# A change to a kernel

A Trainium2 kernel in Tile. Each change is traced through the code before it is run; then its result is given, and at the end why.

## The inputs

From the reference program:

~~~python
D_MODEL = 1024
BATCH = 1
SEQ = 1024
DEPTH = 1
DEC_BATCH = 8
DEC_SEQ = 4
PAST_LEN = 8192
PAGE_SIZE = 128
D_MIX = 2 * D_MODEL
POOL_WIDTH = D_MIX // 4
POOL_WINDOWS = (2, 4, 8, 16)
POOL_GROUPS = len(POOL_WINDOWS)
POOL_GDIM = POOL_WIDTH // POOL_GROUPS
POOL_BUF = max(POOL_WINDOWS) - 1
SSD_WIDTH = D_MIX // 2
SSD_HEAD_DIM = 64
SSD_HEADS = SSD_WIDTH // SSD_HEAD_DIM
SSD_GROUPS = 2
SSD_HPG = SSD_HEADS // SSD_GROUPS
SSD_STATE = 128
SSD_CHUNK = 128
SSD_GN = SSD_GROUPS * SSD_STATE
SSD_CONV_DIM = SSD_WIDTH + 2 * SSD_GN
CONV_WIDTH = 4
LRU_WIDTH = D_MIX // 4
LRU_HEADS = 8
LRU_HDIM = LRU_WIDTH // LRU_HEADS
LRU_C = 8.0
N_MEM = 256
MEM_HEADS = 4
MEM_HDIM = D_MODEL // MEM_HEADS
D_FF = -(-8 * D_MODEL // (3 * 256)) * 256
EPS = 1e-6
OFF_POOL = 0
OFF_Z = OFF_POOL + POOL_WIDTH
OFF_XBC = OFF_Z + SSD_WIDTH
OFF_DT = OFF_XBC + SSD_CONV_DIM
OFF_GATE = OFF_DT + SSD_HEADS
OFF_LRU = OFF_GATE + LRU_WIDTH
N_IN = OFF_LRU + LRU_WIDTH
F32 = jnp.float32
~~~

The reference program's inputs, by name, type and shape:

~~~text
x_prompt: float32 [1, 1024, 1024]
x_sample: float32 [8, 4, 1024]
mem_prompt: float32 [1, 256, 1024]
state_pool: float32 [1, 8, 15, 512]
state_ssd_conv: float32 [1, 8, 3, 1536]
state_ssd: float32 [1, 8, 16, 64, 128]
state_lru_conv: float32 [1, 8, 3, 512]
state_lru: float32 [1, 8, 512]
cache_mem_k: float32 [1, 8, 256, 4, 256]
cache_mem_v: float32 [1, 8, 256, 4, 256]
norm_mix: float32 [1, 1024]
w_in: float32 [1, 1024, 4112]
pool_w: float32 [1, 4, 128, 128]
pool_scale: float32 [1, 512]
ssd_conv_w: float32 [1, 4, 1536]
ssd_conv_b: float32 [1, 1536]
ssd_dt_bias: float32 [1, 16]
ssd_a_log: float32 [1, 16]
ssd_d: float32 [1, 16]
ssd_norm: float32 [1, 1024]
lru_conv_w: float32 [1, 4, 512]
lru_conv_b: float32 [1, 512]
lru_wa: float32 [1, 8, 64, 64]
lru_ba: float32 [1, 8, 64]
lru_wx: float32 [1, 8, 64, 64]
lru_bx: float32 [1, 8, 64]
lru_lambda: float32 [1, 512]
w_out: float32 [1, 2048, 1024]
norm_mem: float32 [1, 1024]
w_mem_q: float32 [1, 1024, 1024]
w_mem_k: float32 [1, 1024, 1024]
w_mem_v: float32 [1, 1024, 1024]
w_mem_o: float32 [1, 1024, 1024]
norm_ffn: float32 [1, 1024]
w_ffn_gate: float32 [1, 1024, 2816]
w_ffn_up: float32 [1, 1024, 2816]
w_ffn_down: float32 [1, 2816, 1024]
norm_final: float32 [1024]
~~~

## The kernel

This version passes the check below. Parts that the changes do not touch are left out, as marked.

~~~python
import heapq
import itertools
from contextlib import ExitStack
import concourse.bass as bass
import concourse.tile as tile
from concourse import mybir
from concourse._compat import with_exitstack
F32 = mybir.dt.float32
F32R = mybir.dt.float32r
AF = mybir.ActivationFunctionType
OP = mybir.AluOpType
PSUM = bass.MemoryType.PSUM
P = 128
SEQ, NB, NS = 1024, 8, 4
ST = NB * NS
T = SEQ + ST
CW = 352
NCH = 3
LASTP = SEQ - 2 * CW
DM = 1024
KD = DM // P
FF = 2816
FT = FF // P
NG, GK = 3, 3
F0 = NG * GK * 2
NB8 = ("B11", "B12", "B21", "B22", "T1", "T2", "T3", "T4")
LAST = ((0, 384), (384, 768), (768, T))
POOL_WINDOWS = (2, 4, 8, 16)
EPS = 1e-6
NCK = SEQ // P
CY = 15 + CW
TH = T // 2
HB = TH // 2
def _offsets():
    widths = dict(conv=16 * 5, pscale=4, gmix=8, gmem=8, gffn=8, gfin=8, gssd=8, dskip=8, alog=16, dtb=16,
                  lba=4, lbx=4, lam=4, lh0=32, sconv=288, lconv=96, icnt=64)
    out, at = {}, 0
    for k, w in widths.items():
        out[k] = (at, at + w)
        at += w
    return out, at
COFF, NCONST = _offsets()
MOFF = dict(tri=(0, 128), ident=(128, 256), tris=(256, 352), blk=(352, 448), bsel=(448, 456))
NMASK = 456
# ... lines 45 to 48 left out
NSMALL = _at
@with_exitstack
def hybrid_step(ctx, tc, xT, memT, consts_d, masks_d, wbd_d, poolw_d, spool_d, w_kv, w_xbc, w_dt, w_lg, w_pool, w_z, h0_d,
# ... lines 52 to 55 left out
    cp = ctx.enter_context(tc.tile_pool(name="cp", bufs=1))
    wp = ctx.enter_context(tc.tile_pool(name="wp", bufs=2))
    sl = ctx.enter_context(tc.tile_pool(name="sl", bufs=28))
    ps_ = ExitStack()
    ps = ps_.enter_context(tc.tile_pool(name="ps", bufs=4, space=PSUM))
    dr = ctx.enter_context(tc.tile_pool(name="dr", bufs=1, space=bass.MemoryType.DRAM))
    cnt = [0]
    sm_bufs = 5
    def nm(s):
        cnt[0] += 1
        return f"{s}{cnt[0]}"
    def slot(dt=F32, name="s"):
        return sl.tile([P, T], dt, tag="slot", name=nm(name))
    now, queue = [0], []
    def spawn(gen):
        step(gen)
    def step(gen):
        n = next(gen, None)
        if n is not None:
            heapq.heappush(queue, (now[0] + n, next(order), gen))
    def tick():
        now[0] += 1
        while queue and queue[0][0] <= now[0]:
            step(heapq.heappop(queue)[2])
    def drain():
        while queue:
            tick()
    order = itertools.count()
    def mmps():
        return ps.tile([P, CW], F32, tag="mm", name=nm("mm"), bufs=3)
    def smps(shape=(P, 512), name="sm"):
        return ps.tile(list(shape), F32, tag="sm", name=nm(name), bufs=sm_bufs)
    def load_split(src, n, second):
        hi = wp.tile([P, n], F32R, tag="whi", name=nm("whi"), bufs=2, padded_shape=[P, 1024])
        lo = wp.tile([P, n], F32R, tag="wlo", name=nm("wlo"), bufs=2, padded_shape=[P, 1024])
        split_into(src, n, hi, lo, second)
        return hi, lo
    def split_into(src, n, hi, lo, second=nc.vector):
        for a in range(0, n, 512):
            b = min(a + 512, n)
            raw = wp.tile([P, b - a], F32, tag="wraw", name=nm("wraw"), bufs=3, padded_shape=[P, 512])
            nc.sync.dma_start(raw, src[:, a:b])
            nc.scalar.activation(hi[:, a:b], raw, AF.Copy)
            (second if a else nc.vector).tensor_tensor(lo[:, a:b], raw, hi[:, a:b].bitcast(F32), op=OP.subtract)
    def strips():
        lists = [(w_xbc[m], DM) for m in (8, 10, 0, 1, 2, 3, 9, 11, 4, 5, 6, 7)]
        lists += [(w_pool[g], DM) for g in range(4)]
        lists += [(w_lg[4 * j + t], DM) for t in range(4) for j in range(2)]
        lists += [(w_z[m], DM) for m in range(8)]
        mixers = len(lists)
        lists += [(w_out2[m], DM) for m in range(8)] + [(w_out1[m], DM) for m in range(8)]
        lists += [(w_q[m], DM) for m in range(8)]
        lists += [(w_o[0, m], 512) for m in range(8)]
        yield from one_ahead(lists, mixers)
    def one_ahead(lists, mixers=0):
        ahead = None
        for i, (s, n) in enumerate(lists):
            w, ahead = ahead, load_split(s, n, nc.gpsimd if i < mixers else nc.vector)
            if w is not None:
                yield w
        yield ahead
    weights = strips()
    def unit(out, w, xs, cols, kk):
        whi, wlo = w
        for k in range(kk):
            a, b = k * P, k * P + P
            xh, xl = xs[k]
            nc.tensor.matmul(out, whi[:, a:b], xh[:, cols], start=k == 0, stop=False)
            nc.tensor.matmul(out, whi[:, a:b], xl[:, cols], start=False, stop=False)
            nc.tensor.matmul(out, wlo[:, a:b], xh[:, cols], start=False, stop=k == kk - 1)
            if k == kk // 2 - 1:
                tick()
        tick()
    def ch(c):
        return slice(c * CW, (c + 1) * CW)
    cst = cp.tile([P, NCONST], F32, name="cst")
    msk = cp.tile([P, NMASK], F32, name="msk")
    ones = cp.tile([P, P], F32, name="ones")
    nc.vector.memset(ones, 1.0)
    def cc(name, i=None, n=1):
        a, b = COFF[name]
        return cst[:, a:b] if i is None else cst[:, a + i:a + i + n]
    def mk(name):
        a, b = MOFF[name]
        return msk[:, a:b]
    ident = mk("ident")
    tri = mk("tri")
    tris = mk("tris")[:ST]
    sp = ctx.enter_context(tc.tile_pool(name="sp", bufs=2))
    def newton(r, v, q):
        nc.scalar.activation(q, v, AF.Sqrt)
        nc.vector.reciprocal(r, q)
        nc.vector.tensor_tensor(q, r, r, op=OP.mult)
        nc.vector.tensor_tensor(q, q, v, op=OP.mult)
        nc.vector.tensor_scalar(q, q, -0.5, 1.5, op0=OP.mult, op1=OP.add)
        nc.vector.tensor_tensor(r, r, q, op=OP.mult)
    ready = [True] * NCH
    def rstd(c, acc, rbc, n0=0, n1=2):
        ready[c] = False
        yield n0
        pv = smps(name="pv")
        w = (P, P, CW - 2 * P)
        for t in range(3):
            nc.tensor.matmul(pv[:w[t], t:t + 1], acc[:, t * P:t * P + w[t]], ones[:, :1], start=True, stop=True)
        v = sp.tile([P, 3], F32, tag="nv", name=nm("nv"))
        r = sp.tile([P, 3], F32, tag="nr", name=nm("nr"))
        q = sp.tile([P, 3], F32, tag="nq", name=nm("nq"))
        nc.gpsimd.memset(v, 1.0)
        nc.vector.tensor_scalar(v[:, :2], pv[:, :2], 1.0 / DM, EPS, op0=OP.mult, op1=OP.add)
        nc.vector.tensor_scalar(v[:w[2], 2:], pv[:w[2], 2:3], 1.0 / DM, EPS, op0=OP.mult, op1=OP.add)
        newton(r, v, q)
        yield n1
        pb = smps(name="pb")
        for t in range(3):
            nc.tensor.transpose(pb[:, t * P:t * P + w[t]], r[:w[t], t:t + 1].to_broadcast([w[t], P]), ident[:w[t], :w[t]])
        nc.scalar.activation(rbc[:, ch(c)], pb[:, :CW], AF.Copy)
        ready[c] = True
    def scaled(c, fn):
        while not ready[c]:
            yield 1
        fn()
    def square_into(acc, src, first, tmp, eng=nc.gpsimd):
        if first:
            nc.scalar.activation(acc, src, AF.Square)
        else:
            nc.scalar.activation(tmp, src, AF.Square)
            eng.tensor_tensor(acc, acc, tmp, op=OP.add)
    def upair(hi, lo, src, gname, m, cols):
        nc.scalar.activation(hi[:, cols], src, AF.Copy, scale=cc(gname, m))
        nc.vector.scalar_tensor_tensor(lo[:, cols], src, cc(gname, m), hi[:, cols].bitcast(F32), op0=OP.mult, op1=OP.subtract)
    ya_dram = dr.tile([P, 8, T], F32, name="ya_dram")
    acs_dram = dr.tile([P, P], F32, name="acs_dram")
    h_dram = dr.tile([P, 8, T], F32, name="h_dram")
    hid_dram = dr.tile([P, FT // 2, 8, TH], F32, name="hid_dram")
    mx_ = ExitStack()
    tp = mx_.enter_context(tc.tile_pool(name="tp", bufs=2))
    sd = mx_.enter_context(tc.tile_pool(name="sd", bufs=1))
    outs = sd.tile([P, NSMALL], F32, name="outs")
    def so(name):
        a, b = SOFF[name]
        return outs[:, a:b]
    def token_rstd(acc, r, v, q):
        pv = smps(name="pv")
        for t in range(9):
            n = min(P, T - t * P)
            nc.tensor.matmul(pv[:n, t:t + 1], acc[:, t * P:t * P + n], ones[:, :1], start=True, stop=True)
        nc.gpsimd.memset(v, 1.0)
        nc.vector.tensor_scalar(v[:, :8], pv[:, :8], 1.0 / DM, EPS, op0=OP.mult, op1=OP.add)
        nc.vector.tensor_scalar(v[:ST, 8:], pv[:ST, 8:9], 1.0 / DM, EPS, op0=OP.mult, op1=OP.add)
        newton(r, v, q)
    kv_order = ExitStack()
    kv_order.enter_context(tc.manual_schedule(engines={mybir.EngineType.Activation, mybir.EngineType.DVE}))
    mhi = [slot(F32R, "mhi")[:, :DM].rearrange("p (k m) -> p k m", k=4) for _ in range(2)]
    mlo = [slot(F32R, "mlo")[:, :DM].rearrange("p (k m) -> p k m", k=4) for _ in range(2)]
    mr = [slot(name="mraw")[:, :DM].rearrange("p (k m) -> p k m", k=4) for _ in range(2)]
    raws = [slot(name="kvw")[:, :DM] for _ in range(6)]
    kvw = {}
    def issue(i, a=0, b=DM):
        nc.sync.dma_start(raws[i % 6][:, a:b], w_kv[i][:, a:b])
    def split(i, part=(0, DM)):
        if part[0] == 0:
            kvw[i] = slot(F32R, "kvh")[:, :DM], slot(F32R, "kvl")[:, :DM]
        b = slice(*part)
        hi, lo = (t[:, b] for t in kvw[i])
        nc.scalar.activation(hi, raws[i % 6][:, b], AF.Copy)
        nc.vector.tensor_tensor(lo, raws[i % 6][:, b], hi.bitcast(F32), op=OP.subtract)
    mem3 = memT.rearrange("(k p) m -> p k m", p=P)
    def load_mem(j, a, b):
        nc.sync.dma_start(mr[j][:, a:b], mem3[:, 4 * j + a:4 * j + b, :])
    def split_mem(j, a, b):
        for k in range(a, b, 2):
            e = min(k + 2, b)
            nc.scalar.activation(mhi[j][:, k:e], mr[j][:, k:e], AF.Copy)
            nc.vector.tensor_tensor(mlo[j][:, k:e], mr[j][:, k:e], mhi[j][:, k:e].bitcast(F32), op=OP.subtract)
    load_mem(0, 0, 1)
    issue(0, 0, P)
    load_mem(0, 1, 2)
    issue(0, P, 512)
    load_mem(0, 2, 4)
    issue(0, 512, DM)
    load_mem(1, 0, 4)
    split_mem(0, 0, 1)
    split(0, (0, P))
    split_mem(0, 1, 2)
    split(0, (P, 512))
    split_mem(0, 2, 4)
    split(0, (512, DM))
    split_mem(1, 0, 4)
    mpairs = [(mhi[k // 4][:, k % 4, :], mlo[k // 4][:, k % 4, :]) for k in range(KD)]
    for i in range(1, 5):
        issue(i)
    u = []
    rb0 = slot(name="rbc")
    acc = slot(name="acc")
    xs = []
    def rstd_all():
        yield 0
        t9 = tp.tile([P, 27], F32, tag="cy", name="t9", bufs=5, padded_shape=[P, CY])
        r, v, q = t9[:, :9], t9[:, 9:18], t9[:, 18:]
        token_rstd(acc, r, v, q)
        yield 1
        for a in range(0, 9, 4):
            pb = smps(name="pb")
            n = min(T - a * P, 512)
            for t in range(a, min(a + 4, 9)):
                w = min(P, T - t * P)
                nc.tensor.transpose(pb[:, (t - a) * P:(t - a) * P + w], r[:w, t:t + 1].to_broadcast([w, P]), ident[:w, :w])
            nc.scalar.activation(rb0[:, a * P:a * P + n], pb[:, :n], AF.Copy)
    def norm_x(c):
        if c == 0:
            u.extend((slot(F32R, "uh"), slot(F32R, "ul")) for _ in range(KD))
        for k in range(KD):
            x, (hi, lo) = xs[k][:, ch(c)], u[k]
            nc.vector.scalar_tensor_tensor(x, x, cc("gmix", k), rb0[:, ch(c)], op0=OP.mult, op1=OP.mult)
            nc.scalar.activation(hi[:, ch(c)], x, AF.Copy)
            (nc.gpsimd if k % 2 else nc.vector).tensor_tensor(lo[:, ch(c)], x, hi[:, ch(c)].bitcast(F32), op=OP.subtract)
    def beside(i):
        if 0 <= i - 1 < KD:
            x = slot(name="x")
            nc.sync.dma_start(x, xT[(i - 1) * P:(i - 1 + 1) * P, :])
            xs.append(x)
        if i + 5 < 16:
            issue(i + 5)
        if i + 1 < 16:
            split(i + 1)
        k = i - 1 - 2
        if 0 <= k < KD:
            square_into(acc, xs[k], k == 0, slot(name="sq") if k else None, nc.vector if k > 4 else nc.gpsimd)
        if k == KD - 1 + 2:
            spawn(rstd_all())
    for m in range(8):
        beside(m)
        pk = ps.tile([P, 256], F32, tag="mm", name=nm("pk"), bufs=3)
        unit(pk, kvw[m], mpairs, slice(0, 256), KD)
        kt = tp.tile([P, 256], F32, tag="cy", name=nm("kt"), bufs=5, padded_shape=[P, CY])
        nc.scalar.activation(kt, pk, AF.Copy)
        nc.scalar.dma_start(ktT[m * P:(m + 1) * P, :], kt)
    wdt = tp.tile([P, KD * 16], F32, tag="cy", name="wdt", bufs=5, padded_shape=[P, CY])
    wdt3 = wdt.rearrange("p (k n) -> p k n", k=KD)
    dpad = slot(F32R, name="dpad")[:, :DM]
    dpad3 = dpad.rearrange("p (k n) -> p k n", k=KD)
    nc.gpsimd.memset(dpad.bitcast(F32), 0.0)
    pv = [ps.tile([P, 512], F32, tag="mm", name=nm("pvv"), bufs=3) for _ in range(3)] + [smps(name="pvv")]
    for k in range(KD):
        beside(8 + k)
        if k == 3:
            nc.sync.dma_start(cst, consts_d)
            nc.sync.dma_start(msk, masks_d)
            nc.sync.dma_start(wdt, w_dt)
        whi, wlo = kvw[8 + k]
        for i in range(2):
            for j in range(2):
                a, e = slice(i * P, (i + 1) * P), slice(j * 512, (j + 1) * 512)
                hi, lo = mpairs[k]
                nc.tensor.matmul(pv[2 * i + j], hi[:, a], whi[:, e], start=k == 0, stop=False)
                nc.tensor.matmul(pv[2 * i + j], lo[:, a], whi[:, e], start=False, stop=False)
                nc.tensor.matmul(pv[2 * i + j], hi[:, a], wlo[:, e], start=False, stop=k == KD - 1)
        tick()
    nc.scalar.activation(dpad3[:, :, :16], wdt3, AF.Copy)
    nc.vector.tensor_tensor(dpad3[:, :, 32:48], wdt3, dpad3[:, :, :16].bitcast(F32), op=OP.subtract)
    drain()
    kv_order.close()
    norm_x(0)
    for i in range(2):
        for j in range(2):
            vn = sd.tile([P, 512], F32, tag="seg", name=nm("vn"), bufs=4)
            if j:
                nc.scalar.activation(vn, pv[2 * i + j], AF.Copy)
            else:
                nc.vector.tensor_copy(vn, pv[2 * i + j])
            nc.scalar.dma_start(vN[i * P:(i + 1) * P, j * 512:j * 512 + 512], vn)
    for c in range(1, NCH):
        norm_x(c)
    def softplus(p, x, n):
        tt = lambda tag: tp.tile([P, n], F32, tag=tag, name=nm("sp"), bufs=1, padded_shape=[P, CY])
        e, t, s = tt("lr"), tt("li"), tt("lh")
        nc.vector.tensor_scalar(e, x, -1.0, None, op0=OP.mult)
        nc.vector.tensor_tensor(e, e, x, op=OP.min)
        nc.scalar.activation(e, e, AF.Exp)
        nc.vector.tensor_scalar(t, e, 2.0, None, op0=OP.add)
        nc.vector.reciprocal(t, t)
        nc.vector.tensor_tensor(t, t, e, op=OP.mult)
        nc.vector.tensor_tensor(s, t, t, op=OP.mult)
        nc.vector.tensor_scalar(p, s, 1.0 / 19, None, op0=OP.mult)
        for d in (17, 15, 13, 11, 9, 7, 5, 3):
            nc.vector.scalar_tensor_tensor(p, p, 1.0 / d, s, op0=OP.add, op1=OP.mult)
        nc.vector.scalar_tensor_tensor(p, p, 1.0, t, op0=OP.add, op1=OP.mult)
        nc.vector.tensor_scalar(t, x, 0.0, None, op0=OP.max)
        nc.vector.scalar_tensor_tensor(p, p, 2.0, t, op0=OP.mult, op1=OP.add)
    dtT = slot(name="dtT")
    dA = sd.tile([P, 144], F32, name="dA")
    acs = sd.tile([P, 144], F32, name="acs")
    dst = sd.tile([P, 144], F32, name="dst")
    eacs = sd.tile([P, 144], F32, name="eacs")
    cd = sd.tile([P, 256], F32, name="cd")
    dt = sd.tile([P, 144], F32, name="dt")
    m4 = sd.tile([P, 4], F32, name="m4")
    hb = sd.tile([P, 8], F32, name="hb")
    def dt_unit(c):
        p = mmps()
        for k in range(KD):
            for j in range(2):
                nc.tensor.matmul(p, dpad3[:, k, :], u[k][j][:, ch(c)], start=k + j == 0, stop=k + j == KD)
        nc.scalar.activation(dtT[:48, ch(c)], p[:48], AF.Copy)
        if c == NCH - 1:
            spawn(time_steps())
    def time_steps():
        dts = tp.tile([48, 96], F32, tag="cy", name="dts", bufs=5, padded_shape=[P, CY])
        nc.vector.tensor_copy(dts.rearrange("p (r t) -> p r t", r=3), dtT[:48, None, SEQ:].to_broadcast([48, 3, ST]))
        yield 3
        pt = smps(name="pdt")
        for t in range(9):
            n = P if t < 8 else 96
            nc.tensor.transpose(pt[:n, t * 48:(t + 1) * 48], dtT[:48, t * P:(t + 1) * P] if t < 8 else dts, ident[:48, :48])
        dtx = tp.tile([P, 144], F32, tag="cy", name="dtx", bufs=5, padded_shape=[P, CY])
        nc.gpsimd.memset(dtx, 0.0)
        dth = lambda n, a, t0, t1: pt[:n, t0 * 48:t1 * 48].rearrange("p (t h) -> p t h", h=48)[:, :, a:a + 16]
        for n, t0, t1 in ((P, 0, 8), (96, 8, 9)):
            d3 = dtx[:n, t0 * 16:t1 * 16].rearrange("p (t h) -> p t h", h=16)
            nc.vector.tensor_tensor(d3, dth(n, 0, t0, t1), cc("dtb")[:n, None, :].to_broadcast([n, t1 - t0, 16]), op=OP.add)
            nc.vector.tensor_tensor(d3, d3, dth(n, 32, t0, t1), op=OP.add)
        softplus(dt, dtx, 144)
        aneg = sd.tile([P, 16], F32, name="aneg")
        nc.scalar.activation(aneg, cc("alog"), AF.Exp)
        nc.vector.tensor_scalar(aneg, aneg, -1.0, None, op0=OP.mult)
        nc.vector.tensor_tensor(dA.rearrange("p (t h) -> p t h", h=16), dt.rearrange("p (t h) -> p t h", h=16),
                                aneg[:, None, :].to_broadcast([P, 9, 16]), op=OP.mult)
        dAb = tp.tile([ST, NB, 16], F32, tag="cy", name="dAb", bufs=5, padded_shape=[P, 23, 16])
        nc.vector.tensor_tensor(dAb, dA[:ST, None, 128:].to_broadcast([ST, NB, 16]),
                                mk("bsel")[:ST][:, :, None].to_broadcast([ST, NB, 16]), op=OP.mult)
        nc.vector.tensor_scalar(m4, cc("lam"), -1.0, None, op0=OP.mult)
        spl = sd.tile([P, 4], F32, name="spl")
        softplus(spl, m4, 4)
        nc.vector.tensor_scalar(m4, spl, -4.0, None, op0=OP.mult)
        nc.vector.tensor_scalar(hb[:, :4], cc("lba"), 0.5, None, op0=OP.mult)
        nc.vector.tensor_scalar(hb[:, 4:], cc("lbx"), 0.5, None, op0=OP.mult)
        yield 8
        pa = smps(name="pa")
        nc.tensor.matmul(pa[:, 0:128], tri, dA[:, :128], start=True, stop=True)
        nc.tensor.matmul(pa[:96, 128:144], tris, dA[:ST, 128:], start=True, stop=True)
        nc.tensor.matmul(pa[:, 144:272], ones, dA[:, :128], start=True, stop=True)
        nc.tensor.matmul(pa[:96, 272:288], mk("blk")[:ST], dA[:ST, 128:], start=True, stop=True)
        nc.tensor.matmul(pa[:, 288:416], ones[:ST], dAb.rearrange("p b h -> p (b h)"), start=True, stop=True)
        nc.gpsimd.memset(acs, 0.0)
        nc.vector.tensor_copy(acs[:, :128], pa[:, :128])
        nc.vector.tensor_copy(acs[:96, 128:], pa[:96, 128:144])
        nc.gpsimd.memset(dst, 0.0)
        nc.vector.tensor_tensor(dst[:, :128], pa[:, 144:272], acs[:, :128], op=OP.subtract)
        nc.vector.tensor_tensor(dst[:96, 128:], pa[:96, 272:288], acs[:96, 128:], op=OP.subtract)
        nc.scalar.activation(dst, dst, AF.Exp)
        nc.scalar.activation(eacs, acs, AF.Exp)
        nc.scalar.activation(cd[:, :128], pa[:, 144:272], AF.Exp)
        nc.scalar.activation(cd[:, 128:], pa[:, 288:416], AF.Exp)
        yield 4
        pat = smps((P, P), name="pat")
        nc.tensor.transpose(pat, acs[:, :128], ident)
        at = tp.tile([P, P], F32, tag="cy", name="acsT", bufs=5, padded_shape=[P, CY])
        nc.vector.tensor_copy(at, pat)
        nc.sync.dma_start(acs_dram, at)
    c0 = COFF["conv"][0]
    nc.vector.tensor_scalar(cst[:, c0:c0 + 60], cst[:, c0:c0 + 60], 0.5, None, op0=OP.mult)
    smp = lambda t: t.rearrange("p (b j) -> p b j", b=NB)
    def conv_unit(c, psum, conv_i, sstate, pout, sout, prev, y):
        raw = tp.tile([P, 3 + CW], F32, tag="raw", name=nm("raw"), bufs=3)
        if c == 0:
            nc.gpsimd.memset(raw[:, :3], 0.0)
        else:
            nc.gpsimd.tensor_copy(raw[:, :3], prev[:, CW:CW + 3])
        w = [cc("conv", conv_i * 5 + j) for j in range(5)]
        n = CW if c < 2 else LASTP
        nc.scalar.activation(raw[:, 3:], psum, AF.Copy)
        nc.scalar.activation(y, psum, AF.Identity, scale=w[3], bias=w[4])
        for j in (2, 1, 0):
            nc.vector.scalar_tensor_tensor(y[:, :n], raw[:, j:j + n], w[j], y[:, :n], op0=OP.mult, op1=OP.add)
        if c == 2:
            rs = tp.tile([P, NB, 7], F32, tag="rs", name=nm("rs"), bufs=2)
            nc.gpsimd.tensor_copy(rs[:, :, 0:3], smp(sstate))
            nc.gpsimd.tensor_copy(rs[:, :, 3:7], smp(raw[:, 3 + n:]))
            for j in (2, 1, 0):
                nc.vector.scalar_tensor_tensor(smp(y[:, n:]), rs[:, :, j:j + 4], w[j], smp(y[:, n:]), op0=OP.mult, op1=OP.add)
            nc.gpsimd.tensor_copy(pout, raw[:, n:n + 3])
            nc.gpsimd.tensor_copy(smp(sout), rs[:, :, 4:7])
        return raw
    xbc = [None] * 12
    def xbc_proj(tiles):
        for m in tiles:
            w = next(weights)
            xbc[m] = slot(name=f"xbc{m}_")
            raw = None
            for c in range(NCH):
                if m == 8:
                    dt_unit(c)
                p = mmps()
                unit(p, w, u, ch(c), KD)
                y = tp.tile([P, CW], F32, tag="cy", name=nm("cy"), bufs=5, padded_shape=[P, CY])
                raw = conv_unit(c, p, m, cc("sconv", m * 24, 24), so("psconv")[:, m * 3:m * 3 + 3],
                                so("ssconv")[:, m * 24:m * 24 + 24], raw, y)
                o = xbc[m][:, ch(c)]
                nc.scalar.activation(o, y, AF.Tanh)
                nc.vector.scalar_tensor_tensor(o, o, 1.0, y, op0=OP.add, op1=OP.mult)
    r8 = lambda t: t.rearrange("p (h q) -> p h q", h=8)
    def ssd_prompt(g):
        Bt, Ct = xbc[8 + g], xbc[10 + g]
        hs = sd.tile([P, 512], F32, tag=f"h{g}", name=nm("h"), bufs=1)
        tk = lambda c: slice(c * P, (c + 1) * P)
        h0 = lambda c: c * 16 + g * 8
        bc8 = lambda t, c: t[:, h0(c):h0(c) + 8][:, :, None].to_broadcast([P, 8, 64])
        def load(c):
            segs = [sd.tile([P, 4, P], F32, tag="seg", name=nm("seg"), bufs=4) for _ in range(2)]
            for q in range(2):
                nc.sync.dma_start(segs[q], acs_dram[None, h0(c) + 4 * q:h0(c) + 4 * q + 4, :].to_broadcast([P, 4, P]))
            return segs
        def first(c, segs):
            ea = sd.tile([P, 4, P], F32, tag="ea", name=nm("ea"), bufs=1)
            for q in range(2):
                seg, h = segs[q], h0(c) + 4 * q
                for i in range(2 if c else 0):
                    half = slice(i * 64, i * 64 + 64)
                    nc.scalar.activation(ea[half, 2 * q:2 * q + 2], seg[half].rearrange("p (j i) l -> p i j l", i=2)[:, i], AF.Exp)
                for j in range(4):
                    nc.vector.tensor_scalar(seg[:, j], seg[:, j], acs[:, h + j:h + j + 1], 0.0, op0=OP.subtract, op1=OP.min)
                nc.scalar.activation(seg, seg, AF.Exp)
            pcb = smps(name="pcb")
            nc.tensor.matmul(pcb[:, :P], Bt[:, tk(c)], Ct[:, tk(c)], start=True, stop=True)
            nc.tensor.transpose(pcb[:, P:2 * P], Bt[:, tk(c)], ident)
            cbm = sd.tile([P, P], F32, tag="cbm", name=nm("cbm"), bufs=1)
            nc.vector.tensor_tensor(cbm, pcb[:, :P], tri, op=OP.mult)
            btok = sd.tile([P, P], F32, tag="btok", name=nm("btok"), bufs=1)
            nc.scalar.activation(btok, pcb[:, P:2 * P], AF.Copy)
            px = smps(name="px")
            for j in range(4):
                nc.tensor.transpose(px[:, j * P:(j + 1) * P], xbc[4 * g + j][:, tk(c)], ident)
            xdt = sd.tile([P, 512], F32, tag="xdt", name=nm("xdt"), bufs=2)
            nc.vector.tensor_tensor(r8(xdt), r8(px), bc8(dt, c), op=OP.mult)
            xdd = sd.tile([P, 512], F32, tag="xdd", name=nm("xdd"), bufs=1)
            nc.vector.tensor_tensor(r8(xdd), r8(xdt), bc8(dst, c), op=OP.mult)
            for seg in segs:
                nc.gpsimd.tensor_tensor(seg, seg, cbm[:, None, :].to_broadcast([P, 4, P]), op=OP.mult)
            return segs, ea, xdt, xdd, btok
        def second(c, segs, ea, xdt, xdd, btok):
            yt = sd.tile([P, 4, P], F32, tag="yt", name=nm("yt"), bufs=1)
            j4 = lambda t: t.rearrange("p (j l) -> p j l", j=4)
            if c:
                po = smps(name="po")
                for j in range(4):
                    nc.tensor.matmul(po[:, j * P:(j + 1) * P], hs[:, j * P:(j + 1) * P], Ct[:, tk(c)], start=True, stop=True)
# ... lines 502 to 528 left out
    def ssd_sample(g):
# ... lines 530 to 532 left out
        cs = sd.tile([P, ST], F32, tag="cs", name=nm("cs"), bufs=1)
        nc.scalar.activation(cs, Ct[:, tk], AF.Copy)
        rep3 = lambda t: t[:, None, tk].to_broadcast([P, 3, ST])
        ex = sd.tile([ST, 8, 64], F32, tag="hx", name=nm("ex"), bufs=1, padded_shape=[P, 8, 64])
        nc.vector.tensor_copy(ex, eacs[:ST, hsl][:, :, None].to_broadcast([ST, 8, 64]))
        r3 = [tp.tile([P, 96], F32, tag="r3", name=nm("r3"), bufs=5) for _ in range(5)]
# ... lines 539 to 546 left out
        ebc = sd.tile([P, 4, ST], F32, tag="ebc", name=nm("ebc"), bufs=1)
# ... lines 548 to 551 left out
        cbm = sd.tile([ST, ST], F32, tag="cbms", name=nm("cbms"), bufs=1)
        nc.vector.tensor_tensor(cbm, pcb[:ST, :ST], tris[:, :ST], op=OP.mult)
        b3 = sd.tile([96, P], F32R, tag="b3", name=nm("b3"), bufs=1)
# ... lines 555 to 560 left out
        xdt = sd.tile([96, 512], F32, tag=f"h{g}", name=nm("xdts"), bufs=1, padded_shape=[P, 512])
        nc.vector.tensor_tensor(r8(xdt), r8(px[:96]), bcs(dt), op=OP.mult)
        xdd = sd.tile([96, 512], F32, tag="hx", name=nm("xdds"), bufs=1, padded_shape=[P, 512])
        nc.vector.tensor_tensor(r8(xdd), r8(xdt), bcs(dst), op=OP.mult)
        x3 = sd.tile([96, 512], F32R, tag="x3", name=nm("x3"), bufs=1)
# ... lines 566 to 572 left out
        seg = sd.tile([ST, 8, ST], F32, tag="segs", name=nm("segs"), bufs=1)
# ... lines 574 to 579 left out
        ysm = sd.tile([P, 4, ST], F32, tag="ysm", name=nm("ysm"), bufs=1)
# ... lines 581 to 585 left out
        yof = sd.tile([P, 4, ST], F32, tag="yof", name=nm("yof"), bufs=1)
# ... lines 587 to 589 left out
        def load_state(b):
            h0s.append(sd.tile([P, 512], F32, tag=tags[b % len(tags)], name=nm("h0"), bufs=1))
            nc.sync.dma_start(h0s[-1], h0_d[b, :, g * 512:(g + 1) * 512])
        for b in range(ahead):
            load_state(b)
        for b in range(NB):
# ... lines 596 to 598 left out
            bm = sd.tile([96, P], F32R, tag="bm", name=nm("bm"), bufs=1)
# ... lines 600 to 617 left out
    def ssd():
        yield from ssd_prompt(0)
        spawn(ssd_sample(0))
        yield from ssd_prompt(1)
        yield from ssd_sample(1)
    def lru_unit(t, c, p, raw, wbd, a, s, xgs):
        xc = tp.tile([P, CW], F32, tag="cy", name=nm("xc"), bufs=5, padded_shape=[P, CY])
# ... lines 625 to 631 left out
        lt = lambda n: tp.tile([P, CW], F32, tag="l" + n, name=nm("l" + n), bufs=1, padded_shape=[P, CY])
# ... lines 633 to 640 left out
        xg = tp.tile([P, CW], F32, tag="px", name=nm("xg"), bufs=3, padded_shape=[P, CY])
# ... lines 642 to 652 left out
        tv = tp.tile([P, NB], F32, tag="tv", name=nm("tv"), bufs=2)
# ... lines 654 to 659 left out
    def gate_unit(t, c, p, s):
        gt = tp.tile([P, CW], F32, tag="cy", name=nm("gt"), bufs=5, padded_shape=[P, CY])
        nc.scalar.activation(gt, p, AF.Gelu_apprx_tanh)
        yield 4
        nc.vector.tensor_tensor(gt, s[:, ch(c)], gt, op=OP.mult)
        nc.scalar.dma_start(ya_dram[:, 4 + t, ch(c)], gt)
    def lru():
        for t in range(4):
            wbd = sd.tile([P, 2, P], F32, tag="wbd", name=nm("wbd"), bufs=2)
# ... lines 669 to 672 left out
            for c in range(NCH):
                p = mmps()
                unit(p, w, u, ch(c), KD)
                spawn(lru_unit(t, c, p, raw, wbd, a, s, xgs))
            w = next(weights)
            for c in range(NCH):
                p = mmps()
                unit(p, w, u, ch(c), KD)
                spawn(gate_unit(t, c, p, s))
    H = 15
    def pool_unit(g, win, c, p, raws, pw):
        n = CW if c < 2 else LASTP
        raw = tp.tile([P, H + CW], F32, tag="px", name=nm("praw"), bufs=3)
# ... lines 686 to 691 left out
        if c == 2:
            rs = tp.tile([P, NB, H + NS], F32, tag="prs", name=nm("prs"), bufs=1)
# ... lines 694 to 697 left out
        pl = tp.tile([P, CW], F32, tag="cy", name=nm("pl"), bufs=5, padded_shape=[P, CY])
        s, L, d, i, lo = raw, H + n, 1, 0, 0
        while d < win:
            o = tp.tile([P, H + CW], F32, tag=("li", "lh")[i], name=nm("pws"), bufs=1)
# ... lines 702 to 705 left out
        if c == 0:
            e = tp.tile([P, 16], F32, tag="pe", name=nm("pe"), bufs=1)
            nc.vector.tensor_tensor(e, s[:, H:H + 16], cc("icnt", g * 16, 16), op=OP.mult)
            nc.vector.tensor_tensor(pl[:, :16], e, raw[:, H:H + 16], op=OP.subtract)
        if c == 2:
            s, d, i, lo = rs, 1, 0, 0
            while d < win:
                o = tp.tile([P, NB, H + NS], F32, tag=f"psb{i}", name=nm("psb"), bufs=1)
# ... lines 714 to 720 left out
        ya = tp.tile([P, CW], F32, tag="lr", name=nm("ya"), bufs=1, padded_shape=[P, CY])
        nc.scalar.activation(ya, pp, AF.Copy, scale=cc("pscale", g))
        nc.scalar.dma_start(ya_dram[:, g, ch(c)], ya)
    def pool():
        for g, win in enumerate(POOL_WINDOWS):
            pw = sd.tile([P, P], F32, tag="wbd", name=nm("pw"), bufs=2, padded_shape=[P, 2 * P])
            nc.sync.dma_start(pw, poolw_d[:, g])
            w = next(weights)
            raws = []
            for c in range(NCH):
                p = mmps()
                unit(p, w, u, ch(c), KD)
                spawn(pool_unit(g, win, c, p, raws, pw))
    z_pairs = []
    z_acc = []
    def z_proj(ms):
        for m in ms:
            if m == 0:
                z_acc.extend(sd.tile([P, CW], F32, tag="seg", name=nm("zacc"), bufs=4, padded_shape=[P, 512]) for _ in range(NCH))
# ... lines 740 to 742 left out
            for c in range(NCH):
                p = mmps()
                unit(p, w, u, ch(c), KD)
                zt = tp.tile([P, CW], F32, tag="cy", name=nm("zt"), bufs=5, padded_shape=[P, CY])
                nc.scalar.activation(zt, p, AF.Silu)
                y = xbc[m][:, ch(c)]
                nc.vector.tensor_tensor(y, y, zt, op=OP.mult)
                sq = tp.tile([P, CW], F32, tag="cy", name=nm("sq"), bufs=5, padded_shape=[P, CY]) if m else None
                square_into(z_acc[c], y, m == 0, sq)
                if m < 3:
                    upair(*z_pairs[m], y, "gssd", m, ch(c))
# ... lines 754 to 768 left out
    rp = ctx.enter_context(tc.tile_pool(name="rp", bufs=1))
    rbc = rp.tile([P, T], F32, tag="rbc", name="rbc_ssd")
    bp_ = ExitStack()
    bp = bp_.enter_context(tc.tile_pool(name="bp", bufs=1))
    h = [bp.tile([P, T], F32, tag="h", name=nm("h"), bufs=8) for _ in range(8)]
# ... lines 774 to 777 left out
    def reload():
        for i in range(8):
            t = bp.tile([P, T], F32, tag="yr", name=nm("yr"), bufs=2)
            nc.sync.dma_start(t, ya_dram[:, i, :])
            hi, lo = slot(F32R, "yh"), slot(F32R, "yl")
            nc.scalar.activation(hi, t, AF.Copy)
            nc.vector.tensor_tensor(lo, t, hi.bitcast(F32), op=OP.subtract)
            ypairs.append((hi, lo))
            yield 5
    spawn(reload())
    for m in range(8):
# ... lines 789 to 791 left out
        for c in range(NCH):
            p = mmps()
            unit(p, w, z_pairs, ch(c), 8)
            def evac(m=m, c=c, p=p):
                t = bp.tile([P, CW], F32, tag="ev", name=nm("ev"), bufs=3)
                nc.vector.tensor_tensor(t, p, rbc[:, ch(c)], op=OP.mult)
                nc.gpsimd.tensor_tensor(h[m][:, ch(c)], h[m][:, ch(c)], t, op=OP.add)
            spawn(scaled(c, evac))
    drain()
    u = [(slot(F32R, "uh"), slot(F32R, "ul")) for _ in range(8)]
    def residual(m, c, p, acc, first, gname, tmp, last=True):
        hc = h[m][:, ch(c)]
        nc.vector.tensor_tensor(hc, hc, p, op=OP.add)
        if last:
            square_into(acc, hc, first, tmp)
            if gname:
                upair(*u[m], hc, gname, m, ch(c))
    acc = rp.tile([P, T], F32, tag="acc", name="acc_mem", bufs=1)
    for m in range(8):
        w = next(weights)
        for c in range(NCH):
            p = mmps()
            unit(p, w, ypairs, ch(c), 8)
            tmp = bp.tile([P, CW], F32, tag="ev", name=nm("ev"), bufs=3)
            residual(m, c, p, acc[:, ch(c)], m == 0, "gmem", tmp)
        nc.scalar.dma_start(h_dram[:, m, :], h[m])
    bp_.close()
    s2 = ctx.enter_context(tc.tile_pool(name="s2", bufs=1))
    slot2 = lambda dt, name: s2.tile([P, T], dt, tag="slot2", name=nm(name), bufs=5)
    with ExitStack() as at:
        ap = at.enter_context(tc.tile_pool(name="ap", bufs=1))
        o = [None] * 8
        qq = [None] * 8
        rt = ap.tile([P, 9], F32, name="rt")
        nrt = ap.tile([P, 9], F32, name="nrt")
        def score_scale():
            yield 4
            token_rstd(acc, rt, *(ap.tile([P, 9], F32, name=t) for t in ("tv", "tq")))
            nc.vector.tensor_scalar(rt, rt, 1.0 / 16, None, op0=OP.mult)
            nc.vector.tensor_scalar(nrt, rt, -1.0, None, op0=OP.mult)
        def softmax(src, rows, out, t):
            mx = sp.tile([P, 1], F32, tag="mx", name=nm("mx"), bufs=4)
            sm = sp.tile([P, 1], F32, tag="smx", name=nm("smx"), bufs=4)
            nc.vector.tensor_reduce(mx[:rows], src, axis=mybir.AxisListType.X, op=OP.max)
            nc.vector.tensor_tensor(mx[:rows], mx[:rows], nrt[:rows, t:t + 1], op=OP.mult)
            nc.scalar.activation(out, src, AF.Exp, scale=rt[:rows, t:t + 1], bias=mx[:rows], accum_out=sm[:rows])
            nc.vector.reciprocal(sm[:rows], sm[:rows])
            nc.vector.tensor_scalar(out, out, sm[:rows], None, op0=OP.mult)
        def halves(hi, lo, src, eng=nc.vector):
            nc.scalar.activation(hi, src, AF.Copy)
            eng.tensor_tensor(lo, src, hi.bitcast(F32), op=OP.subtract)
        def q_proj(ms):
            for m in ms:
                qq[m] = (slot(F32R, "qh"), slot(F32R, "ql"))
                w = next(weights)
                for c in range(NCH):
                    p = mmps()
                    unit(p, w, u, ch(c), KD)
                    halves(qq[m][0][:, ch(c)], qq[m][1][:, ch(c)], p)
        def raw_tile(src):
            t = ap.tile([P, 2, 256], F32, tag="kvraw", name=nm("kvraw"), bufs=3)
            nc.sync.dma_start(t, src)
            return t
        def cache_pairs():
            ahead = []
            for hd in range(4):
                for src in (kc_d, vc_d):
                    for b in range(NB):
                        hi = ap.tile([P, 2, 256], F32R, tag="kvhi", name=nm("kvhi"), bufs=3)
                        lo = ap.tile([P, 2, 256], F32R, tag="kvlo", name=nm("kvlo"), bufs=3)
                        halves(hi, lo, raw_tile(src[hd, b]), nc.gpsimd if b % 2 else nc.vector)
                        ahead.append((hi, lo))
                        if len(ahead) > 2:
                            yield ahead.pop(0)
            yield from ahead
        def memory_pair(src):
            t = slot2(F32R, "mem")[:, :DM].rearrange("p (s k m) -> p s k m", s=2, k=2)
            halves(t[:, 0], t[:, 1], raw_tile(src))
            return t
        diag = rp.tile([P, T], F32R, tag="rbc", name="diag")
        nc.gpsimd.memset(diag.bitcast(F32), 0.0)
        twice = ap.tile([2 * ST, ST], F32, name="twice")
# ... lines 874 to 876 left out
        def cached(name, side):
# ... lines 878 to 890 left out
            out = ap.tile([2 * ST, 256], F32, tag="cout", name=nm("cout"), bufs=1)
            nc.scalar.activation(out, pr, AF.Copy)
            return out
        def sample_head(hd):
            def queries(k, hi, lo):
                for part, src in ((hi, qq[2 * hd + k][0]), (lo, qq[2 * hd + k][1])):
                    nc.scalar.activation(part, smp(src[:, SEQ:]).bitcast(F32), AF.Copy)
# ... lines 898 to 901 left out
            pr = ap.tile([P, 256], F32, tag="prob", name=nm("probs"), bufs=4)
# ... lines 903 to 915 left out
        def load_keys():
            a = len(kps) * 256
            kps.append(memory_pair(ktT[a:a + 256, :].rearrange("(k p) m -> p k m", p=P)))
        def head(hd):
# ... lines 920 to 926 left out
            for lt in range(13):
                if lt < 8:
# ... lines 929 to 933 left out
                    prs[lt] = ap.tile([P, 256], F32, tag="prob", name=nm("prob"), bufs=4)
                    softmax(pss, P, prs[lt], lt)
                if 2 <= lt < 10:
                    i = lt - 2
                    if i % 2 == 0:
                        pts[i // 2] = ap.tile([P, 2, 2, 256], F32R, tag="pt", name=nm("pt"), bufs=2)
# ... lines 940 to 957 left out
        def opairs(g):
            r = []
            for m in range(4 * g, 4 * g + 4):
                hi, lo = slot(F32R, "oh"), slot2(F32R, "ol") if m == 4 else slot(F32R, "ol")
                for c in range(NCH):
                    nc.scalar.activation(hi[:, ch(c)], o[m][:, ch(c)], AF.Copy)
                    nc.vector.tensor_tensor(lo[:, ch(c)], o[m][:, ch(c)], hi[:, ch(c)].bitcast(F32), op=OP.subtract)
                r.append((hi, lo))
            return r
# ... lines 967 to 978 left out
        def w_o_first(op):
            for m in range(8):
                w = next(weights)
                if m < 7:
                    nc.sync.dma_start(h[m + 1], h_dram[:, m + 1, :])
                for c in range(NCH):
                    p = mmps()
                    unit(p, w, op, ch(c), 4)
                    residual(m, c, p, None, False, None, None, last=False)
# ... lines 988 to 990 left out
        rbc = rp.tile([P, T], F32, tag="rbc", name="rbc_ffn")
    fp_ = ExitStack()
    fp = fp_.enter_context(tc.tile_pool(name="fp", bufs=1, reuse_waits="tile"))
    def both(t, c):
        return t.rearrange("p (s t) -> p s t", s=2)[:, :, c * HB:(c + 1) * HB]
    def rstd2(c):
# ... lines 997 to 999 left out
        for i, a, n in cuts:
            nc.tensor.matmul(pv[:n, i:i + 1], acc[:, a:a + n], ones[:, :1], start=True, stop=True)
        v, r, q = (sp.tile([P, 6], F32, tag=t, name=nm(t)) for t in ("nv", "nr", "nq"))
        nc.gpsimd.memset(v, 1.0)
# ... lines 1004 to 1015 left out
    def pair(hi, lo, src):
        nc.scalar.activation(hi, src, AF.Copy)
        nc.vector.tensor_tensor(lo, src, hi.bitcast(F32), op=OP.subtract)
    def four(t):
        return t.rearrange("p (s t) -> p s t", s=4)
# ... lines 1021 to 1036 left out
    def sums(c, n1):
        T4[c] = four(slot2(F32, "t4"))
        for k in range(4):
            u4 = UN.pop((k, c))
            tt = fp.tile([P, 4, HB], F32, tag="as", name=nm("tt"), bufs=2)
# ... lines 1042 to 1052 left out
    def last_sums():
        for c in range(2):
            for k in range(4):
                X["T4", k, c] = X.pop(("B12", k, c))
                pair(*X["T4", k, c], T4[c][:, k])
    held = []
    def hold():
        m = len(held)
        if m % 2 == 0:
            hold.at = [(wp if m < 4 else fp).tile([P, DM], F32R, tag=t if m < 4 else "b" + t, name=nm(t), bufs=2) for t in ("whi", "wlo")]
        hi, lo = (t[:, m % 2 * 512:m % 2 * 512 + 512] for t in hold.at)
        split_into(w_o[1, m], 512, hi, lo)
        held.append((hi, lo))
    def lefts(pairs):
        raws = []
        def load(i):
            r = [fp.tile([P, DM], F32, tag="ar", name=nm("ar"), bufs=4, padded_shape=[P, T]) for _ in range(2)]
            n = pairs[i][2]
            for k in range(2):
                for t, src in zip(r, pairs[i]):
                    nc.sync.dma_start(t[:, k * n:k * n + n], src[:, k * n:k * n + n])
            raws.append(r)
        load(0)
        for i, (_, _, z) in enumerate(pairs):
# ... lines 1077 to 1083 left out
            sa, sb = (fp.tile([P, DM], F32, tag="as", name=nm("as"), bufs=2, padded_shape=[P, T]) for _ in range(2))
# ... lines 1085 to 1093 left out
    def split_left(srcs, z):
        pool, b = (fp, "b") if next(tiles) % 2 else (wp, "")
        hi, lo = (pool.tile([P, DM], F32R, tag=b + t, name=nm(t), bufs=2) for t in ("whi", "wlo"))
        for j, src in enumerate(srcs):
            a = slice(j * z, j * z + z)
            nc.scalar.activation(hi[:, a], src, AF.Copy)
            nc.vector.tensor_tensor(lo[:, a], src, hi[:, a].bitcast(F32), op=OP.subtract)
        return hi, lo
    batches = []
    def fetch():
        x = next(gen, None)
        if x is not None:
            batches.append(x)
        return x
    def block():
        while len(batches) <= 2 and fetch():
            pass
        w = batches[0].pop(0)
        if not batches[0]:
            batches.pop(0)
        return w
    PRODUCTS = ("B11", 0, True), ("T2", 1, True), ("B21", 0, False), ("T3", 1, False), ("T1", 2, True), ("T4", 3, True), ("B22", 2, False)
    NF2 = FT // 2
    GW = 2 * GK * P
# ... lines 1118 to 1121 left out
    for c in range(2):
        for m in range(8):
# ... lines 1124 to 1130 left out
            if m:
                sq = fp.tile([P, 2, HB], F32, tag="sq2", name=nm("sq"), bufs=2)
                nc.scalar.activation(sq, both(h[m], c), AF.Square)
                nc.gpsimd.tensor_tensor(both(acc, c), both(acc, c), sq, op=OP.add)
            else:
                nc.scalar.activation(both(acc, c), both(h[m], c), AF.Square)
            if c and m % 2:
                fetch()
# ... lines 1139 to 1146 left out
    ps = ps_.enter_context(tc.tile_pool(name="ps2", bufs=2, space=PSUM, reuse_waits="tile"))
    DOWN = ("B11", 0, True), ("T2", 1, True), ("B21", 0, False), ("T3", 2, True), ("T1", 3, True), ("T4", 2, False), ("B22", 3, False)
    def product(i, w, G, c, kk, k0=0, table=PRODUCTS):
        xb, g, begins = table[i]
        whi, wlo = w
        for k in range(kk):
            a, b = k * P, k * P + P
            xh, xl = X[xb, k0 + k, c]
            out = G[g][:, c, :HB]
            nc.tensor.matmul(out, whi[:, a:b], xh, start=begins and k == 0, stop=False, skip_group_check=True)
            nc.tensor.matmul(out, whi[:, a:b], xl, start=False, stop=False, skip_group_check=True)
            nc.tensor.matmul(out, wlo[:, a:b], xh, start=False, stop=k == kk - 1, skip_group_check=True)
        tick()
    def strassen(kk, after, by_part=False, k0=0, table=PRODUCTS):
        G = {}
        if by_part:
            ws = [block() for _ in range(7)]
            for c in range(2):
                for i in range(7):
                    g = PRODUCTS[i][1]
                    if g not in G:
                        G[g] = ps.tile([P, 2, 512], F32, tag="st", name=nm("st"), bufs=3)
                    product(i, ws[i], G, c, kk)
                    after(i, slice(c, c + 1), G)
                G = {}
            return
        for i in range(7):
            g = table[i][1]
            if g not in G:
                G[g] = ps.tile([P, 2, 512], F32, tag="st", name=nm("st"), bufs=3)
# ... lines 1177 to 1180 left out
    def temps():
        t = slot2(F32, "tm")
        return [t[:, i * TH:(i + 1) * TH].rearrange("p (c t) -> p c t", c=2) for i in range(2)]
# ... lines 1184 to 1191 left out
        def split():
            yield wait
            nc.scalar.activation(hi, lo.bitcast(F32), AF.Copy)
            nc.vector.tensor_tensor(lo, lo.bitcast(F32), hi.bitcast(F32), op=OP.subtract)
            for c in range(2):
                X[b, 4 + f, c] = hi[:, c * HB:(c + 1) * HB], lo[:, c * HB:(c + 1) * HB]
        spawn(split())
    def load_h(m):
        h[m] = slot(name="h") if m < 3 else slot2(F32, "h")
        nc.sync.dma_start(h[m], h_dram[:, m, :])
    hid, ws = [], []
    def load_hidden():
        f = F0 + len(hid)
        hi, lo = slot(F32R, "hh"), slot(F32R, "hl")
        nc.sync.dma_start(lo.bitcast(F32), hid_dram[:, f // 2, f % 2 * 2:f % 2 * 2 + 2].rearrange("p s t -> p (s t)"))
        hid.append((hi, lo))
        yield 6
        nc.scalar.activation(hi, lo.bitcast(F32), AF.Copy)
        nc.vector.tensor_tensor(lo, lo.bitcast(F32), hi.bitcast(F32), op=OP.subtract)
    def last_strip():
        t = slot(F32R, "wd")
        m, nf = len(ws), FT - F0
        ws.append((t[:, :nf * P], t[:, nf * P:2 * nf * P]))
        raw = wp.tile([P, nf * P], F32, tag="wraw", name=nm("wraw"), bufs=3)
        nc.sync.dma_start(raw, w_down[m, :, F0 * P:])
        yield 4
        hi, lo = ws[m]
        nc.scalar.activation(hi, raw, AF.Copy)
        nc.vector.tensor_tensor(lo, raw, hi.bitcast(F32), op=OP.subtract)
    tail = [load_hidden] * 4 + [last_strip] * 8
    room = [0]
    def feed(n, wait=6):
        room[0] += n
        while len(hids) < 7 * NG * GK and room[0] >= 1:
            load_right(wait if wait else 3 + len(hids) * 3 // 4)
            room[0] -= 1
        while len(hids) == 7 * NG * GK and tail and room[0] >= (2 if tail[0] is load_hidden else 1):
            room[0] -= 2 if tail[0] is load_hidden else 1
            spawn(tail.pop(0)())
# ... lines 1231 to 1245 left out
    def beside():
        yield from normed(1, 2, 1)
        yield 1
        yield from sums(0, 2)
        yield from sums(1, 2)
# ... lines 1251 to 1253 left out
    for c in range(2):
        for n in range(4):
            whi, wlo = w4[n]
            st = ps.tile([P, 2, 512], F32, tag="st", name=nm("st"), bufs=3)
# ... lines 1258 to 1334 left out
    W = []
# ... lines 1336 to 1348 left out
            def down(i, cs, G):
                at = G[DOWN[i][1]][:, cs, :HB]
                if (g, i) == (0, 0):
                    nc.scalar.activation(W[m], at, AF.Copy)
                else:
                    to = (W[m], W[m], h11, h22, h22, h21, h12)[i]
                    nc.vector.tensor_tensor(to, to, at, op=add)
                if g == NG - 1 and i == 1:
                    for x in (h22, h21, h12):
                        nc.gpsimd.tensor_tensor(x, x, W[m], op=add)
                if m == 3:
                    feed(3)
# ... lines 1361 to 1367 left out
    ps = ps_.enter_context(tc.tile_pool(name="ps3", bufs=4, space=PSUM, reuse_waits="tile"))
    if True:
        def finish(a, b, sq, n0, n1):
# ... lines 1371 to 1373 left out
            v, r, q = (fp.tile([P, 4], F32, tag=t, name=nm(t), bufs=2) for t in ("fv", "fr", "fq"))
            nc.gpsimd.memset(v, 1.0)
            cuts = [(t, t * P, min(n, t * P + P)) for t in range(-(-n // P))]
            for t, i, j in cuts:
                nc.tensor.matmul(pv[:j - i, t:t + 1], acc[:, a + i:a + j], ones[:, :1], start=True, stop=False)
                nc.tensor.matmul(pv[:j - i, t:t + 1], sq[:, i:j], ones[:, :1], start=False, stop=True)
            k = n // P
            nc.vector.tensor_scalar(v[:, :k], pv[:, :k], 1.0 / DM, EPS, op0=OP.mult, op1=OP.add)
# ... lines 1382 to 1393 left out
        for a, b in LAST:
            for m in range(8):
                p = ps.tile([P, b - a], F32, tag="mm", name=nm("mm"), bufs=3)
# ... lines 1397 to 1399 left out
                sq = fp.tile([P, b - a], F32, tag="ar", name=nm("sq"), bufs=4, padded_shape=[P, T])
                if m:
                    nc.scalar.activation(sq, hc, AF.Square)
                    if m < 7:
                        nc.gpsimd.tensor_tensor(acc[:, a:b], acc[:, a:b], sq, op=OP.add)
                else:
                    nc.scalar.activation(acc[:, a:b], hc, AF.Square)
                nc.scalar.activation(hc, hc, AF.Copy, scale=cc("gfin", m))
            spawn(finish(a, b, sq, *((3, 3) if b < T else (0, 0))))
        drain()
    fp_.close()
    ps_.close()
_OUTS = dict(yT=(DM, T), ktT=(DM, 256), vN=(256, DM), smallo=(P, NSMALL), pssd=(P, DM), sssd=(NB, P, DM))
def _layout(i):
    import numpy as np
    c = np.ascontiguousarray
    def strips(w, kk=None):
        k, m = w.shape
        return c(w.reshape(k // P, P, m // P, P).transpose(2, 1, 0, 3).reshape(m // P, P, k))
    def feat(v):
        f = v.shape[-1]
        v = v.reshape(-1, f // P, P)
        return c(v.transpose(2, 1, 0)).reshape(P, -1)
    def rows(v):
        return np.broadcast_to(v.reshape(1, -1), (P, v.size))
# ... lines 1425 to 1444 left out
    m[:ST, 256:352] = np.tile((ss <= ls) & (ss // NS == ls // NS), 3)
    m[:ST, 352:448] = np.tile(ss // NS == ls // NS, 3)
# ... lines 1447 to 1455 left out
    a["poolw_d"] = c(i["pool_w"][0].transpose(1, 0, 2))
    a["w_kv"] = np.concatenate([strips(i["w_mem_k"][0]), i["w_mem_v"][0].reshape(KD, P, DM)])
    a["w_xbc"] = strips(part[2])
    a["w_dt"] = c(part[3].reshape(KD, P, 16).transpose(1, 0, 2).reshape(P, KD * 16))
    a["w_lg"] = np.concatenate([strips(part[5]), strips(part[4])])
    a["w_pool"] = strips(part[0])
# ... lines 1462 to 1481 left out
    def back(name, *lead):
        a, b = SOFF[name]
        n = int(np.prod(lead))
        return c(s[:, a:b].reshape(P, -1, n).transpose(2, 1, 0).reshape(1, *lead, -1))
# ... lines 1486 to 1491 left out
def kernel(**inputs):
    import numpy as np
    import concourse.bacc as bacc
    from concourse.bass_utils import run_bass_kernel_spmd
    arrays = _layout({k: np.asarray(v) for k, v in inputs.items()})
    nc = bacc.Bacc("TRN2", target_bir_lowering=False, num_devices=1, dynamic_dma_scratch_size=1024)
    args = {k: nc.dram_tensor(k, a.shape, mybir.dt.from_np(a.dtype), kind="ExternalInput").ap() for k, a in arrays.items()}
    args |= {k: nc.dram_tensor(k, s, F32, kind="ExternalOutput").ap() for k, s in _OUTS.items()}
    with tile.TileContext(nc) as tc:
        hybrid_step(tc, **args)
    r = run_bass_kernel_spmd(nc, [arrays], core_ids=[0])
    return _unlayout(r.results[0])
~~~

## The check

Each version is built for the chip and then run in the instruction-level simulator with its race detector on. The run must end, and the outputs must be finite and agree with the reference within bounds. A version can fail by a data race, a semaphore race, a deadlock, NaN or inf, wrong values, a read of memory that it has not written, or a refusal by the build. The simulator fills memory that was never written with NaN and refuses most reads of bytes that still belong to an earlier tile. Tile gives a tile its slot at its first write; tiles of one tag take their slots in the order in which the code first writes them, while other ready work may be reordered; a deadlock over slots is found when the kernel is built.

## Change 1, to the kernel above

~~~diff
--- before.py
+++ after.py
@@ -278,10 +278,10 @@
             issue(i + 5)
         if i + 1 < 16:
             split(i + 1)
-        k = i - 1 - 2
+        k = i - 1 - 1
         if 0 <= k < KD:
-            square_into(acc, xs[k], k == 0, slot(name="sq") if k else None, nc.vector if k > 4 else nc.gpsimd)
-        if k == KD - 1 + 2:
+            square_into(acc, xs[k], k == 0, slot(name="sq") if k else None, nc.vector)
+        if k == KD - 1:
             spawn(rstd_all())
     for m in range(8):
         beside(m)
~~~

### Trace

1. The hunks, in order, all inside `beside(i)`.
 - `k = i - 1 - 1`: squares of `xs[k]` move from i = k+3 to i = k+2. This touches `xs`, `acc` and the "slot" tag of pool `sl` (28 buffers).
 - The last argument of `square_into` becomes `nc.vector` for every k. The adds for k = 1 to 4 leave GpSimd.
 - `if k == KD - 1:` replaces `KD - 1 + 2`, so `spawn(rstd_all())` moves. It touches `acc`, `t9` (tag "cy"), PSUM tag "sm", `rb0`, `ones` and `ident`.

2. Index of the squares. `xs.append(x)` runs when `0 <= i - 1 < KD`, so xs[k] is appended in `beside(k+1)`.
 - First trip: i = 2, k = 0, and xs already holds entries 0 and 1.
 - Middle: i = 5, k = 3, with xs of length 5.
 - Last: i = 9, k = 7, with xs of length 8 since `beside(8)`.
 No index fails. The DMA into `x` is traced one call before its `AF.Square`, so the dependency is recorded and the read waits for it. This is only a shorter lead.

3. Is the add on VectorE legal? `eng.tensor_tensor(acc, acc, tmp, op=OP.add)` has two SBUF inputs of [P, T] F32, both starting at partition 0, so both start in one quadrant. The old code already used `nc.vector` for k > 4. For k = 0 `acc` is written by `nc.scalar.activation(acc, src, AF.Square)`, and the later adds follow through tracked dependencies.

4. Does the earlier square crowd the slots? Each square after k = 0 still takes one `sq`. The slots live around i = 9 are 4 (mhi, mlo), 6 raws, acc, up to 8 x, two or three kvh/kvl pairs and one sq: about 24 to 26. `rb0` adds one when first written. `dpad` is first written by the memset ahead of the value loop and adds another. That comes near 28, but kv pairs and sq tiles are released as their readers finish, so no cycle is shown by these lines.

5. When is `rstd_all` spawned? Before the change, k = 9 meant i = 12, which is trip 4 of the value loop, where the call is `beside(8 + k)`. Now k = 7 means i = 9, which is trip 1. The last square sits just above the spawn in the same call, so `acc` is complete in traced order when `token_rstd` reads it.

6. The ticks by hand. Let `now` be N during trip 1. `spawn` steps the generator to `yield 0` and pushes (N, ...).
 - End of trip 1: `tick()` sets now = N+1, and N <= N+1, so `token_rstd(acc, r, v, q)` is traced. Then `yield 1` pushes N+2, which is not due at N+1.
 - End of trip 2: now = N+2, and the second stage is traced: the transposes and the copies into `rb0`.

7. What do the two stages read? Stage one reads `acc`, `ones` (memset at the top) and immediates, with no constant tile. `v` is memset before its partial writes. Nothing is unwritten there.
 Stage two holds `nc.tensor.transpose(pb[...], r[:w, t:t + 1].to_broadcast([w, P]), ident[:w, :w])`. `ident = mk("ident")` is `msk[:, 128:256]`. Who writes `msk` first? The only load printed is in the value loop: `if k == 3:` then `nc.sync.dma_start(msk, masks_d)`. That is trip 3, after the tick that ends trip 2.

8. Could another path delay the transposes beyond trip 3? The heap holds only this generator here: the printed spawns of other generators all come later in the code. `tick()` is called once per trip of this loop, and `unit` is not called in it. Nothing else postpones stage two.
 In the old order the spawn came in trip 4, token_rstd at the end of trip 4 and the transposes at the end of trip 5, both after the load in trip 3.

9. Can Tile's scheduling move the load ahead of the read? Dependencies follow the traced accesses: the transpose is recorded as a reader of `msk` before any writer, so the later DMA becomes a write that must follow this read. `msk` takes its slot at its first write, which has not happened when the read is traced. No reordering yields valid identity bytes, on any schedule.

10. Remaining places. In tag "cy", `t9` is now first written before `wdt`; five buffers hold kt, t9 and wdt. In PSUM, "sm" has 5 buffers, with one held by the fourth `pvv` and others free for `pv` and `pb`. `norm_x(0)` reads `cc("gmix", k)` after `drain()`, by which time the load of `cst` in trip 3 is traced. These hold.

11. Weighing. The engine change and the square shift look sound. The spawn shift puts nine PE transposes, traced at the end of trip 2, ahead of the `msk` load in trip 3, so `ident` is read before anything has written it. This is certain on every schedule. NaN in `rb0` would only be a consequence of it. The expected first failure is a read of memory never written.

Verdict before the run: it reads memory that it has not written, or goes out of bounds (chance of passing: 3 in 100).

### Result

The version read memory that it had not written, or went out of bounds.

~~~text
RuntimeError: Attempt to read data for sbuf tensor msk_72 (id: 7) accessed memory that's uninitialized
~~~

## Trying a fix

Step 7 found this fault: the tensor `msk_72` in the message is `msk`, read through `ident` before its load in trip 3. The repair tried here traces that load before trip 2's closing `tick()`; moving the guard to trip 2 keeps the earlier spawn.

~~~diff
--- before.py
+++ after.py
@@ -299,5 +299,5 @@
     for k in range(KD):
         beside(8 + k)
-        if k == 3:
+        if k == 2:
             nc.sync.dma_start(cst, consts_d)
             nc.sync.dma_start(msk, masks_d)
~~~

The load of `msk` is now traced inside trip 2, before the `tick()` that traces the transposes, so they wait for it. `wdt` still follows `t9` in tag "cy". The remaining risk is slots: about 25 to 28 of the 28 may be held when `rb0` is first written. The older pair and the last `sq` are released by work already traced, so a deadlock is unlikely. Tag "sm" needs five buffers at most and has five. Chance of passing: 90 in 100.

The patched version passed the check.

The run confirms that the load traced in trip 2 ends the fault, and that tag "slot" and tag "sm" still fit. The patched version was not run on a chip. It cures the fault and keeps every line of the change. It gives up no part of it: `wdt` only claims its "cy" buffer one trip sooner, still behind `t9`. No other printed place needs mending. The three edits of `beside` were not run singly.

## Why change 1 failed

Tile takes dependencies from the accesses in traced order, so a load traced after a read becomes a write that follows it, and no wait can supply the data.

In the passing kernel the spawn fell in trip 4, behind the load.

A chip would be harmed as well (not run). The Trainium skill's page "TensorE: Matmul & The Clock Gate" gives the transpose as `out = in.T @ identity`, so leftover SBUF bytes would go into `rb0`, which `norm_x` multiplies into every x.

The trace in hindsight. The forecast was right, and by the true cause. Steps 6 and 7 decided it.

Step 4's doubt about slots is settled: the build found no slot deadlock. The patched version keeps the other edits and passed with them together.

To carry over. When a change moves a generator of delayed work, or the writes that it depends on, count the ticks to each of its stages and check that whatever the stage reads, here the identity in `msk`, has its write traced before that read.
